# A change to a kernel

A Trainium2 kernel in Tile. Each change is traced through the code before it is run; then its result is given, and at the end why.

## The inputs

From the reference program:

~~~python
D_MODEL = 2048
BATCH = 1
SEQ = 512
DEPTH = 1
DEC_BATCH = 1
DEC_SEQ = 256
PAST_LEN = 128
MIX_WIDTH = D_MODEL
F_WIDTH = MIX_WIDTH // 2
F_GROUPS = 8
F_CH = F_WIDTH // F_GROUPS
A_WIDTH = MIX_WIDTH - F_WIDTH
HEAD_DIM = 64
N_Q_HEADS = A_WIDTH // HEAD_DIM
N_KV_HEADS = 4
GQA_GROUP = N_Q_HEADS // N_KV_HEADS
KV_WIDTH = N_KV_HEADS * HEAD_DIM
IN_WIDTH = F_WIDTH + A_WIDTH + 2 * KV_WIDTH
WINDOW = 128
BLOCK = 128
ROPE_THETA = 10000.0
D_FF = 4 * D_MODEL
EPS = 1e-6
NEG_INF = -1e30
kernel_name = "hymba_fnet_swa_encoder"
_drawn_inputs = setup_inputs
def setup_inputs(seed: int = 0) -> dict:
    key = jax.random.key(seed)
    ks = jax.random.split(key, 16)
    f32 = jnp.float32
    nrm = lambda k, shape, s: jax.random.normal(k, shape, f32) * s
    return {
        'x_prompt': nrm(ks[0], (BATCH, SEQ, D_MODEL), 1.0),
        'x_sample': nrm(ks[1], (DEC_BATCH, DEC_SEQ, D_MODEL), 1.0),
        'ln_mix_g': 1.0 + nrm(ks[2], (DEPTH, D_MODEL), 0.02),
        'w_in': nrm(ks[3], (DEPTH, D_MODEL, IN_WIDTH), D_MODEL ** -0.5),
        'w_fourier': nrm(ks[4], (DEPTH, F_GROUPS, F_CH, F_CH), F_CH ** -0.5),
        'attn_sink': nrm(ks[5], (DEPTH, N_Q_HEADS), 0.5),
        'out_norm_fourier_g': 1.0 + nrm(ks[6], (DEPTH, F_WIDTH), 0.02),
        'out_norm_attn_g': 1.0 + nrm(ks[7], (DEPTH, A_WIDTH), 0.02),
        'w_out': nrm(ks[8], (DEPTH, MIX_WIDTH, D_MODEL), MIX_WIDTH ** -0.5),
        'ln_mlp_g': 1.0 + nrm(ks[9], (DEPTH, D_MODEL), 0.02),
        'w_up': nrm(ks[10], (DEPTH, D_MODEL, D_FF), D_MODEL ** -0.5),
        'w_down': nrm(ks[11], (DEPTH, D_FF, D_MODEL), D_FF ** -0.5),
        'ln_final_g': 1.0 + nrm(ks[12], (D_MODEL,), 0.02),
    }
def setup_inputs(seed=0):
    import zlib
    import numpy as np
    out = dict(_drawn_inputs(seed))
    spreads = {}
    factors = {'attn_sink': 8.0,
     'out_norm_fourier_g': 5.141,
     'out_norm_attn_g': 5.351,
     'ln_mlp_g': 3.671,
     'ln_final_g': 2.914}
    for name, (base, spread) in spreads.items():
        noise = np.random.default_rng([zlib.crc32(name.encode()), seed]).standard_normal(out[name].shape)
        drawn = base * np.exp(spread * noise) if base else spread * noise
        out[name] = __import__('jax').numpy.asarray(drawn.astype(out[name].dtype))
    for name, factor in factors.items():
        out[name] = (out[name] * factor).astype(out[name].dtype)
    return out
~~~

## The kernel

This version passes the check below. Parts that the changes do not touch are left out, as marked.

~~~python
import heapq
import math
from contextlib import ExitStack
import numpy as np
import concourse.bass as bass
import concourse.tile as tile
from concourse import mybir
from concourse._compat import with_exitstack
F32 = mybir.dt.float32
F32R = mybir.dt.float32r
BF16 = mybir.dt.bfloat16
AF = mybir.ActivationFunctionType
ALU = mybir.AluOpType
AX = mybir.AxisListType
PSUM = bass.MemoryType.PSUM
DRAM = bass.MemoryType.DRAM
P = 128
D = 2048
SEQ = 512
DSEQ = 256
T = SEQ + DSEQ
NM = T // P
NK = D // P
DFF = 8192
NFF = DFF // P
FG = 8
NH = 16
NKV = 4
HD = 64
IN_W = 2560
EPS = 1e-6
HALF = T // 2
NEG = -1e30
@with_exitstack
def hybrid_encoder(ctx: ExitStack, tc: tile.TileContext, a: dict):
    nc = tc.nc
    ctx.enter_context(tc.manual_schedule(engines={mybir.EngineType.PE}))
    def f32(ap):
        return ap.bitcast(F32)
    cpool = ctx.enter_context(tc.tile_pool(name="cpool", bufs=1))
    wpool = ctx.enter_context(tc.tile_pool(name="wpool", bufs=1))
    dpool = ctx.enter_context(tc.tile_pool(name="dpool", bufs=1, space=DRAM))
    ident = cpool.tile([P, P], F32, tag="ident", name="ident")
    ones = cpool.tile([P, P], F32, tag="ones", name="ones")
    nc.vector.memset(ones[:], 1.0)
    mhalf = cpool.tile([P, 8], F32, tag="mhalf", name="mhalf")
    nc.vector.memset(mhalf[:], -0.5)
    def edge(pool):
        pool.tile([P, 56], F32, tag="edge", name="edge")
    def stat(name, w=NM):
        return cpool.tile([P, w], F32, tag=name, name=name)
    def split(hi, lo, src, scale=None):
        if scale is None:
            nc.scalar.activation(hi, src, AF.Copy)
            nc.vector.tensor_tensor(out=lo, in0=src, in1=f32(hi), op=ALU.subtract)
        else:
            nc.scalar.activation(hi, src, AF.Copy, scale=scale)
            nc.vector.scalar_tensor_tensor(
                out=lo, in0=src, scalar=scale, in1=f32(hi), op0=ALU.mult, op1=ALU.subtract
            )
    def wload(src, na, nb, pool=wpool, bufs=2):
        raw = pool.tile([P, na, nb], F32, tag="raw", name="raw", bufs=bufs)
        nc.sync.dma_start(raw[:], src)
        return raw
    def wsplit(raw, g=None):
        hi = wpool.tile(raw.shape, F32R, tag="wh", name="wh", bufs=4)
        lo = wpool.tile(raw.shape, F32R, tag="wl", name="wl", bufs=4)
        if g is None:
            split(hi[:], lo[:], raw[:])
        else:
            for i in range(raw.shape[1]):
                split(hi[:, i, :], lo[:, i, :], raw[:, i, :], g(i))
        return hi, lo
    def wpiece(src, na, nb, g=None):
        return wsplit(wload(src, na, nb), g)
    def rsqrt_of(out, ss, n, w, engine=nc.vector):
        engine.tensor_scalar(
            out=out, in0=ss, scalar1=1.0 / n, scalar2=EPS, op0=ALU.mult, op1=ALU.add
        )
        nc.gpsimd.tensor_tensor(out=out, in0=out, in1=mhalf[:, :w], op=ALU.pow)
    def x_rows(m):
        return a["x_prompt"][m * P : (m + 1) * P, :] if m < 4 else a["x_sample"][(m - 4) * P : (m - 3) * P, :]
    def out_rows(m):
        return a["y_prompt"][m * P : (m + 1) * P, :] if m < 4 else a["y_sample"][(m - 4) * P : (m - 3) * P, :]
# ... lines 85 to 88 left out
    zf_d = [dpool.tile([P, T], F32, tag=f"zf{i}", name=f"zf{i}") for i in range(FG)]
    zk_d = [dpool.tile([P, T], F32, tag=f"zk{i}", name=f"zk{i}") for i in range(2)]
    zq_d = [dpool.tile([2 * P, T], F32, tag=f"zq{i}", name=f"zq{i}") for i in range(NKV)]
    qr_d = [[dpool.tile([2 * P, T], F32, tag=f"q{c}{i}", name=f"q{c}{i}") for c in "hl"] for i in range(NKV - 1)]
    of_d = dpool.tile([FG * P, T], F32, tag="of", name="ofd")
    oa_d = [dpool.tile([NH * HD, P], F32, tag=f"oa{i}", name=f"oad{i}") for i in range(NM)]
    y1_d = [[dpool.tile([P, 512], F32, tag=f"y1_{m}_{n}", name=f"y1_{m}_{n}") for n in range(4)] for m in range(NM)]
    x1_d = [[dpool.tile([P, 512], F32, tag=f"x1_{m}_{n}", name=f"x1_{m}_{n}") for n in range(4)] for m in range(NM)]
    w1_d = {x: [[dpool.tile([P, 4, 256], F32, tag=f"{x}{g}{e}", name=f"{x}{g}{e}") for e in range(2)] for g in range(2)] for x in ("s1", "s2")}
    b11_d = [dpool.tile([P, 8, HALF], F32, tag=f"b11{o}", name=f"b11{o}") for o in "hl"]
    s_d = [[dpool.tile([P, 2, HALF], F32, tag=f"s{i}_{j}", name=f"sd{i}_{j}") for j in range(NFF // 4)] for i in range(7)]
    gall = cpool.tile([P, 3 * NK], F32, tag="gall", name="gall")
# ... lines 101 to 103 left out
    def transpose4(ps, src):
        for i in range(4):
            nc.tensor.transpose(ps[:, i * P : (i + 1) * P], src[:, i * P : (i + 1) * P], ident[:])
    def scale_rows(tmp_pool, ps, g, bufs=None):
        tmp = tmp_pool.tile([P, 4, P], F32, tag="tmp", name="tmp", bufs=bufs)
        gb = g.rearrange("p (k o) -> p k o", o=1).to_broadcast([P, 4, P])
        nc.vector.tensor_tensor(out=tmp[:], in0=ps[:].rearrange("p (k t) -> p k t", k=4), in1=gb, op=ALU.mult)
        return tmp
    def transpose_scale_split(ps, tmp_pool, src, g, hi, lo, bufs=None):
        transpose4(ps, src)
        split(hi, lo, scale_rows(tmp_pool, ps, g, bufs)[:])
    out_w = {o: [] for o in ((half, n) for half in range(2) for n in range(4))}
    out_seq = [(half, n, j) for half, n in out_w for j in range(4)]
    raws = {}
    def out_load(i):
        half, n, j = out_seq[i]
        k0 = half * 8 + 2 * j
        src = w_out[:, k0 : k0 + 2, n * 512 : (n + 1) * 512]
        if 4 <= i < 20 and j >= 2:
            raws[i] = ap_.tile([P, FG, P], F32, tag="ofr", name="raw", bufs=2)[:].rearrange("p (a b) t -> p a (b t)", a=2)
            nc.sync.dma_start(raws[i], src)
        else:
            raws[i] = wload(src, 2, 512)
    def out_split(i, more=True):
        half, n, j = out_seq[i]
        k0 = half * 8 + 2 * j
        out_w[half, n].append(wsplit(raws.pop(i), (lambda r: gcat[:, k0 + r : k0 + r + 1]) if half else None))
        if i >= 4:
            i += 4 if i + 4 < 20 or i < 18 else 2 if i >= 20 else len(out_seq)
        else:
            i += 2 if more else len(out_seq)
        if i < len(out_seq):
            out_load(i)
    of_raw = {}
    def load_of(m, tiles=None):
        of_raw[m] = tiles or [
            op.tile([P, FG, P], F32, tag=f"of{'hl'[m - 1]}-1", name="ofr")
            if m < 3 else ap_.tile([P, FG, P], F32, tag="ofr", name="ofr", bufs=2)
        ]
        for i, raw in enumerate(of_raw[m]):
            k = raw.shape[1]
            src = of_d[i * k * P : (i + 1) * k * P, m * P : (m + 1) * P]
            nc.sync.dma_start(raw[:], src.rearrange("(k p) t -> p k t", p=P))
    vctx = ExitStack()
    vp = vctx.enter_context(tc.tile_pool(name="vp", bufs=1, side="right", reuse_waits="tile"))
    vhl = vp.tile([P, NM, NKV, 2, HD], F32R, tag="vhl", name="vhl")
    edge(vp)
    kctx = ExitStack()
    with ExitStack() as ph:
        hp = ph.enter_context(tc.tile_pool(name="hp", bufs=1, reuse_waits="tile"))
        pp = ph.enter_context(tc.tile_pool(name="pp1", bufs=6, space=PSUM))
        xr = [[hp.tile([P, 8, HALF], F32, tag=f"xr{k}{t}", name=f"xr{k}{t}") for t in range(2)] for k in range(2)]
        xs = [hp.tile([P, 2, 8, HALF], F32R, tag=f"xs{i}", name=f"xs{i}") for i in range(2)]
        rb = hp.tile([P, T], F32, tag="rb", name="rb")
# ... lines 158 to 163 left out
        def load7(n):
# ... lines 165 to 168 left out
            for i, x in enumerate(terms7.get(s, (s,))[:2]):
                if n < 2 or i > 0:
                    raw = wpool.tile([P, 4, 256], F32, tag="raw", name="raw", bufs=2)
                else:
                    raw = hq["p"].tile([P, 4, 256], F32, tag="wr", name="wr", bufs=5)
# ... lines 174 to 180 left out
        def sum7(n):
            if n >= NP7:
                return
            s, g, e = names7[n // 4], n // 2 % 2, n % 2
            if s in terms7:
                x, y = raw7[n]
                nc.vector.tensor_tensor(out=x[:], in0=x[:], in1=y[:], op=terms7[s][2])
                if s in w1_d:
                    nc.gpsimd.dma_start(w1_d[s][g][e][:], x[:])
        def high7(n):
            if n >= NP7:
                return
            x = raw7[n][0]
            wh = wpool.tile([P, 4, 256], F32R, tag="wh", name="wh", bufs=4)
            nc.scalar.activation(wh[:], x[:], AF.Copy)
            w7[n] = wh
        def low7(n):
            if n >= NP7:
                return
            x, wh = raw7.pop(n)[0], w7[n]
            wl = wpool.tile([P, 4, 256], F32R, tag="wl", name="wl", bufs=4)
            nc.vector.tensor_tensor(out=wl[:], in0=x[:], in1=f32(wh[:]), op=ALU.subtract)
            w7[n] = (wh, wl)
        def product7(n):
# ... lines 205 to 208 left out
            if e == 0 and opens:
                for r in range(2):
                    tag, bufs = ("f", 2) if bank == "Y" and g == 1 else ("ps", 6)
                    ps7[bank, g, r] = pp.tile([P, 512], F32, tag=tag, name="p7", bufs=bufs)
# ... lines 213 to 221 left out
        def out7(n):
# ... lines 223 to 228 left out
            for r in range(2):
# ... lines 230 to 233 left out
                else:
                    z = hq["p"].tile([P, HALF], F32, tag=f"z{c}{t}", name="z7", bufs=2 if how else 4)
# ... lines 236 to 241 left out
        def part(x, e):
            return x if x.shape[1] == 4 else x[:, 4 * e : 4 * e + 4]
        def xsum(out, x, y, e):
            nc.vector.tensor_tensor(out=part(out, e), in0=part(x, e), in1=part(y, e), op=ALU.subtract)
        def xhigh(hi, x, e):
            nc.scalar.activation(part(hi, e), part(x, e), AF.Copy)
        def xlow(lo, x, hi, e):
            nc.vector.tensor_tensor(out=part(lo, e), in0=part(x, e), in1=f32(part(hi, e)), op=ALU.subtract)
        (b11, b12), (b21, b22) = [[x[:] for x in row] for row in xr]
        (h0, l0), (h1, l1) = [[x[:, o] for o in range(2)] for x in xs]
        fx = {}
        def place(x, k, t):
            fx[x] = hp.tile([P, 8, HALF], F32R, tag=f"xr{k}{t}", name=f"xf{k}{t}")[:]
        def difference(e):
            fx["d"] = hq["p"].tile([P, 4, HALF], F32, tag="d7", name="d7")[:]
            xsum(fx["d"], b22, b12, e)
        def second_block():
            place("h12", 0, 0)
            place("l12", 1, 1)
        def first_block():
            place("h11", 0, 1)
            place("l11", 1, 0)
            for x, d in (("h11", 0), ("l11", 1)):
                nc.sync.dma_start(f32(fx[x]), b11_d[d][:])
        high_at, low_at = {}, {}
        def step(at, n, fn):
            at.setdefault(n, []).append(fn)
# ... lines 269 to 290 left out
        with tc.tile_pool(name="xp", bufs=2, reuse_waits="tile") as xp:
            wv = [xp.tile([P, 4, 256], F32, tag="raw", name="raw", bufs=4) for _ in range(4)]
            places = xs[1][:].rearrange("p o k t -> p (o k t)").rearrange("p (r o i t) -> p r o i t", r=6, o=2, i=4)
            places = [places[:, i] for i in range(6)]
            places += [xp.tile([P, 2, 4, P], F32R, tag="vt", name="vt", bufs=2)[:] for _ in range(2)]
            xhl = {}
            def load_x(m):
                xt = xp.tile([P, D], F32, tag="xt", name=f"xt{m}", bufs=3)
                if m < 2:
                    for q in range(4):
                        qs = slice(q * 512, (q + 1) * 512)
                        nc.sync.dma_start(xt[:, qs], x_rows(m)[:, qs])
                else:
                    nc.sync.dma_start(xt[:], x_rows(m))
                return xt
            def row_norm(m, xt):
                nc.scalar.activation(xt[:], xt[:], AF.Square, accum_out=ss0[:, m : m + 1])
                rsqrt_of(r0[:, m : m + 1], ss0[:, m : m + 1], D, 1, nc.gpsimd)
            def v_proj(m, between=None):
                pv = pp.tile([P, 512], F32, tag="ps", name="pv")
# ... lines 311 to 324 left out
                pg = pv[:, :256].rearrange("p (g d) -> p g d", g=NKV)
                return lambda: split(vhl[:, m, :, 0, :], vhl[:, m, :, 1, :], pg, r0[:, m : m + 1])
            def row_scale(m):
                dg = xp.tile([P, P], F32, tag="dg", name="dg", bufs=1)
                nc.gpsimd.tensor_scalar(
                    out=dg[:], in0=ident[:], scalar1=r0[:, m : m + 1], scalar2=1.0, op0=ALU.mult, op1=ALU.mult
                )
                pb = pp.tile([P, 512], F32, tag="f", name="pb", bufs=2)
                nc.tensor.matmul(pb[:, :P], ones[:], dg[:], start=True, stop=True)
                nc.scalar.copy(rb[:, m * P : (m + 1) * P], pb[:, :P])
            def load_wv(j):
                nc.sync.dma_start(wv[j][:], w_in[:, 4 * j : 4 * j + 4, IN_W - 256 :])
            gt = xp.tile([2 * 32, P], F32, tag="gt", name="gt", bufs=1)
            def load_gains(r, *names, queue=nc.sync):
                for x in names:
                    n = a[x].shape[0] // P
                    queue.dma_start(gt[r : r + n, :], a[x].rearrange("(k p) -> k p", p=P))
                    r += n
            def gains(r, n, c0):
                pg = pp.tile([P, 512], F32, tag="f", name="pg", bufs=2)
                nc.tensor.transpose(pg[:, :n], gt[r : r + n, :], ident[r : r + n, r : r + n])
                nc.vector.tensor_scalar(out=gall[:, c0 : c0 + n], in0=pg[:, :n], scalar1=1.0, scalar2=None, op0=ALU.mult)
# ... lines 347 to 354 left out
            def four(m):
                pts = [pp.tile([P, 512], F32, tag="ps", name="pt") for _ in range(4)]
                for j in range(4):
                    transpose4(pts[j], xts[m][:, j * 512 : (j + 1) * 512])
                    if m == 0 and j == 0:
                        gains(0, NK, 0)
                return pts
            def evacuate(m, pts, js, between=lambda: None):
# ... lines 363 to 378 left out
                for j in js:
                    hi, lo, raw = made[j]
                    nc.scalar.activation(hi, raw, AF.Copy)
                for j in js:
                    hi, lo, raw = made[j]
                    nc.vector.tensor_tensor(out=lo, in0=raw, in1=f32(hi), op=ALU.subtract)
            def split_wv(j):
                wv[j] = wsplit(wv[j])
            def idle(n):
                pw = pp.tile([P, 512], F32, tag="f", name="pw", bufs=2)
                for i in range(n):
                    nc.tensor.matmul(pw[:, :P], ones[:], ones[:], start=True, stop=True)
# ... lines 391 to 430 left out
        with tc.tile_pool(name="hq", bufs=1, reuse_waits="tile") as hq["p"], tc.manual_schedule(
# ... lines 432 to 450 left out
        zp = ph.enter_context(tc.tile_pool(name="zp", bufs=2, reuse_waits="tile"))
        fctx = ExitStack()
        fp = fctx.enter_context(tc.tile_pool(name="fp", bufs=1, reuse_waits="tile"))
        cc = fp.tile([P, 2, P], F32, tag="cc", name="cc")
        nc.sync.dma_start(cc[:], a["c_chan"])
        tabh = fp.tile([P, 4, 256], F32R, tag="tabh", name="tabh")
        tabl = fp.tile([P, 4, 256], F32R, tag="tabl", name="tabl")
        for i in range(2):
            tab = fp.tile([P, 2, 256], F32, tag="zf", name="tab", bufs=2)
            nc.sync.dma_start(tab[:], a["c_pos"][:, 2 * i : 2 * i + 2, :])
            split(tabh[:, 2 * i : 2 * i + 2, :], tabl[:, 2 * i : 2 * i + 2, :], tab[:])
        ssf = fp.tile([P, T], F32, tag="ssf", name="ssf")
        fst = {}
        def load_group(g):
            wf = fp.tile([P, P], F32, tag="wf", name="wf", bufs=2)
            nc.sync.dma_start(wf[:], a["w_fourier"][g])
            z = fp.tile([P, T], F32, tag="zf", name="zf", bufs=2)
            nc.sync.dma_start(z[:], zf_d[g][:])
            fst[g] = (z, wf)
        def fold(g):
            z, wf = fst.pop(g)
            nc.vector.tensor_tensor(out=z[:], in0=z[:], in1=rb[:], op=ALU.mult)
            pc = pp.tile([P, 512], F32, tag="f", name="pc", bufs=2)
            cw = fp.tile([P, 2, 2, P], F32R, tag="cw", name="cw", bufs=2)
            for i in range(2):
                nc.tensor.matmul(pc[:, i * P : (i + 1) * P], cc[:, i, :], wf[:], start=True, stop=True)
            split(cw[:, 0], cw[:, 1], pc[:, :256].rearrange("p (s d) -> p s d", s=2))
            e = fp.tile([P, 320], F32, tag="fe", name="fe")
            o = fp.tile([P, 256], F32, tag="fo", name="fo")
            s = fp.tile([P, 6, P], F32, tag="fs", name="fs")
# ... lines 481 to 495 left out
            sh = fp.tile([P, 6, P], F32R, tag="sh", name="sh")
            sl = fp.tile([P, 6, P], F32R, tag="sl", name="sl")
            split(sh[:], sl[:], s[:])
            ah = fp.tile([P, 6, P], F32R, tag="ah", name="ah")
            al = fp.tile([P, 6, P], F32R, tag="al", name="al")
            fst[g] = (sh, sl, cw, ah, al)
        def stage1(g, b):
            sh, sl, cw, ah, al = fst[g]
            pa = pp.tile([P, 512], F32, tag="f", name="pa", bufs=2)
            if b == 0:
# ... lines 506 to 509 left out
                t = fp.tile([P, 2, P], F32, tag="ft", name="ft")
                nc.scalar.copy(t[:], v[:, :, 1, :])
                nc.vector.tensor_tensor(out=t[:], in0=v[:, :, 0, :], in1=t[:], op=ALU.add)
                split(ah[:, 0:2, :], al[:, 0:2, :], t[:])
                return
            for q in range(2):
# ... lines 516 to 523 left out
            v = bass.AP(v.tensor, v.offset, [v.ap[0], [step, 2], [1, P]])
            split(ah[:, 2 * b : 2 * b + 2, :], al[:, 2 * b : 2 * b + 2, :], v)
            if b == 1:
                split(ah[0:1, 2, :], al[0:1, 2, :], pa[0:1, 0:128])
            elif b == 2:
                split(ah[0:1, 5, :], al[0:1, 5, :], pa[0:1, 256:384])
        def stage2(g):
            ah, al = fst.pop(g)[3:]
            pe = pp.tile([P, 512], F32, tag="f", name="pe", bufs=2)
            pz = pp.tile([P, 512], F32, tag="f", name="pz2", bufs=2)
# ... lines 534 to 537 left out
            of = fp.tile([P, T], F32, tag="of", name="of")
# ... lines 539 to 544 left out
            else:
                sq = fp.tile([P, T], F32, tag="zf", name="sq", bufs=2)
# ... lines 547 to 550 left out
        def fourier_norm():
            ps_r = pp.tile([P, 512], F32, tag="f", name="ps_r", bufs=2)
            for m in range(NM):
                nc.tensor.matmul(ps_r[:, m : m + 1], ssf[:, m * P : (m + 1) * P], ones[:, 0:1], start=True, stop=True)
            rsqrt_of(r1[:], ps_r[:, :NM], FG * P, NM)
            fctx.close()
        kt = {}
        def open_attention():
            kp = kt["kp"] = kctx.enter_context(tc.tile_pool(name="kp", bufs=1, side="right", reuse_waits="tile"))
            for name, shape, src in (
                ("mask", [P, 384], a["c_mask"]), ("cosr", [P, T], a["c_cos"]), ("sinr", [P, T], a["c_sin"]),
                ("sink", [P, 64], a["attn_sink"].partition_broadcast(P)),
            ):
                kt[name] = kp.tile(shape, F32, tag=name, name=name)
                nc.sync.dma_start(kt[name][:, : src.shape[1]], src)
            kt["kdh"] = kp.tile([P, NKV, T], F32R, tag="kdh", name="kdh")
            kt["kdl"] = kp.tile([P, NKV, T], F32R, tag="kdl", name="kdl")
        def rotate(x, y, t0, engine=nc.gpsimd):
            shape = x.shape
            cb, sb = (
                kt[c][: shape[0], t0].rearrange("p (o t) -> p o t", o=1).to_broadcast(shape) for c in ("cosr", "sinr")
            )
            engine.tensor_tensor(out=y, in0=y, in1=sb, op=ALU.mult)
            nc.vector.tensor_tensor(out=x, in0=x, in1=cb, op=ALU.mult)
            nc.vector.tensor_tensor(out=x, in0=x, in1=y, op=ALU.add)
        def rows2(src, s):
            t0 = slice(s * HALF, (s + 1) * HALF)
            x, y = (kt["kp"].tile([P, 1, 512], F32, tag=c, name=c, bufs=n)[:, :, :HALF] for c, n in (("rx", 2), ("ry", 2)))
            z = src[:, t0].rearrange("p (o t) -> p o t", o=1)
            nc.sync.dma_start(x, z)
            for r in range(0, P, 64):
                nc.sync.dma_start(y[r : r + 32], z[r + 32 : r + 64])
                nc.sync.dma_start(y[r + 32 : r + 64], z[r : r + 32])
            rotate(x, y, t0)
            return x[:, 0, :], t0
        def keys(i, s):
            x, t0 = rows2(zk_d[i], s)
            kdh, kdl = kt["kdh"], kt["kdl"]
            for r in range(2):
                g, rs = 2 * i + r, slice(r * HD, (r + 1) * HD)
                for h in (slice(0, 64), slice(64, 128)):
                    nc.scalar.activation(kdh[h, g, t0], x[rs], AF.Copy)
                for h in (slice(0, 64), slice(64, 128)):
                    nc.vector.tensor_tensor(out=kdl[h, g, t0], in0=x[rs], in1=f32(kdh[rs, g, t0]), op=ALU.subtract)
        def queries(g, i, s):
            rs = slice(i * P, (i + 1) * P)
            x, t0 = rows2(zq_d[g][rs], s)
            hi = kt["kp"].tile([P, HALF], F32R, tag="rh", name="rh", bufs=2)
            split(hi[:], x, x, HD ** -0.5)
            nc.scalar.dma_start(qr_d[g][0][rs, t0], f32(hi[:]))
            nc.scalar.dma_start(qr_d[g][1][rs, t0], x)
        units = [(b, g) for b in range(NM) for g in range(NKV)]
        state = {}
        def load_q(u):
            b, g = units[u]
            t0 = slice(b * P, (b + 1) * P)
            rows = lambda src: src[:, t0].rearrange("(h d) t -> d h t", d=HD)
            x = kt["kp"].tile([P, 4, P], F32, tag="rx", name="rx", bufs=2)
            state[u] = {"x": x}
            if g < NKV - 1:
                nc.sync.dma_start(x[0:64], rows(qr_d[g][0]))
                nc.sync.dma_start(x[64:128], rows(qr_d[g][1]))
                return
            y = kt["kp"].tile([P, 4, P], F32, tag="ry", name="ry", bufs=2)
            nc.sync.dma_start(x[0:64], rows(zq_d[g]))
            nc.sync.dma_start(y[0:32], rows(zq_d[g])[32:64])
            nc.sync.dma_start(y[32:64], rows(zq_d[g])[0:32])
            state[u]["y"] = y
        def rotate_q(u):
            b, g = units[u]
            if g == NKV - 1:
                rotate(state[u]["x"][:HD], state[u].pop("y")[:HD], slice(b * P, (b + 1) * P), nc.vector)
        def split_q(u):
            x = state[u].pop("x")
            qs = state[u]["qs"] = kt["kp"].tile([P, 4, P], F32R, tag="qs", name="qs", bufs=2)
            if units[u][1] < NKV - 1:
                nc.scalar.activation(qs[:], x[:], AF.Copy)
                return
            nc.scalar.activation(qs[0:64], x[0:64], AF.Copy, scale=HD ** -0.5)
            nc.vector.scalar_tensor_tensor(
                out=qs[64:128], in0=x[0:64], scalar=HD ** -0.5, in1=f32(qs[0:64]), op0=ALU.mult, op1=ALU.subtract
            )
        todo = {}
        def after(piece, fn):
            todo.setdefault(piece, []).append(fn)
        for g in range(FG):
            p0 = 1 + g
            after(p0 - 1, lambda g=g: load_group(g))
            after(p0, lambda g=g: fold(g))
            for b in range(3):
                after(p0 + 1 + b // 2 * 0.5, lambda g=g, b=b: stage1(g, b))
            after(p0 + 2, lambda g=g: stage2(g))
        after(10.5, fourier_norm)
        after(11, open_attention)
        jobs = [lambda i=i, s=s: keys(i, s) for i in range(2) for s in range(2)]
        jobs += [lambda g=g, i=i, s=s: queries(g, i, s) for g in range(NKV - 1) for i in range(2) for s in range(2)]
        for i, fn in enumerate(jobs):
            after(11 + 0.5 * i, fn)
        for u in range(2):
            after(17 + u, lambda u=u: (load_q(u), split_q(u)))
        after(18.5, lambda: load_of(0, [kt["kp"].tile([P, 4, P], F32, tag="ry", name="ofr", bufs=2) for _ in range(2)]))
# ... lines 652 to 656 left out
        def piece_load(p):
            if p < n_in:
                j, c0 = p % 4, cols[p // 4]
                in_raw[p] = wload(w_in[:, 4 * j : 4 * j + 4, c0 : c0 + 256], 4, 256)
            elif p < n_in + 2:
                out_load(p - n_in)
        def piece_split(p):
            if p < n_in:
                in_w[p] = wsplit(in_raw.pop(p))
                piece_load(p + 2)
            else:
                out_split(p - n_in, p - n_in < 2)
# ... lines 669 to 673 left out
        for piece in range(n_in):
# ... lines 675 to 677 left out
            if j == 0:
                ps = [[pp.tile([P, 512], F32, tag="ps", name="pz") for _ in range(2)] for _ in range(2)]
            piece_split(piece + 1)
            wh, wl = in_w.pop(piece)
            for c in range(2):
# ... lines 683 to 696 left out
                if j == 3:
                    zs = zp.tile([P, T], F32, tag="zs", name="zs")
# ... lines 699 to 709 left out
    op = out_ctx.enter_context(tc.tile_pool(name="op", bufs=1, reuse_waits="tile"))
    att = ExitStack()
    ap_ = att.enter_context(tc.tile_pool(name="att", bufs=2, reuse_waits="tile"))
    pp3 = att.enter_context(tc.tile_pool(name="pp3", bufs=1, space=PSUM, reuse_waits="tile"))
    mask, sink, kdh, kdl = (kt[c] for c in ("mask", "sink", "kdh", "kdl"))
    def key_blocks(b):
        lo, hi = (0, 3) if b < 4 else (4, 5)
        return max(lo, b - 1), min(hi, b + 1)
    def qk(u, heads):
        b, g = units[u]
        k0, k1 = key_blocks(b)
        nk = (k1 - k0 + 1) * P
        st = state[u]
        for h in heads:
            s = tiles.pop("s", None) or pp3.tile([P, 512], F32, tag="s", name="s", bufs=3)
            st[f"s{h}"] = s
            for n, kd in enumerate((kdl, kdh)):
                nc.tensor.matmul(s[:, :nk], st["qs"][:, h, :], kd[:, g, k0 * P : k0 * P + nk], start=(n == 0), stop=(n == 1))
    def row_max(u, heads):
        b, g = units[u]
# ... lines 730 to 733 left out
        if heads[0] == 0:
            for x, w in (("mx", 4), ("nm", 4), ("rs", 4), ("es", 4), ("p", 4 * 384)):
                st[x] = ap_.tile([P, w], F32, tag=x, name=x)
# ... lines 737 to 748 left out
    def exps(u, heads):
        b, g = units[u]
        k0, k1 = key_blocks(b)
        nk = (k1 - k0 + 1) * P
        st = state[u]
        for h in heads:
            nc.scalar.activation(
                st["p"][:, h, :nk], st["p"][:, h, :nk], AF.Exp, bias=st["nm"][:, h : h + 1],
                accum_out=st["rs"][:, h : h + 1],
            )
        if heads[-1] == 3:
            nc.scalar.activation(st["es"][:], st["es"][:], AF.Exp)
    def normalize(u):
        k0, k1 = key_blocks(units[u][0])
        nk = (k1 - k0 + 1) * P
        st = state[u]
        rs, es, p = st["rs"], st["es"], st["p"]
        nc.vector.tensor_tensor(out=rs[:], in0=rs[:], in1=es[:], op=ALU.add)
        nc.vector.reciprocal(out=rs[:], in_=rs[:])
        for h in range(4):
            nc.gpsimd.tensor_scalar(
                out=p[:, h, :nk], in0=p[:, h, :nk], scalar1=rs[:, h : h + 1], scalar2=1.0, op0=ALU.mult, op1=ALU.mult
            )
        st["pt"] = {}
    def trans(u, kb):
# ... lines 774 to 777 left out
        pt = tiles.pop("t", None) or pp3.tile([P, 512], F32, tag="t", name="t", bufs=3)
        for h in range(4):
            nc.tensor.transpose(pt[:, h * P : (h + 1) * P], st["p"][:, h, kb * P : (kb + 1) * P], ident[:])
        th = ap_.tile([P, 512], F32R, tag="th", name="th", bufs=4)
        tl = ap_.tile([P, 512], F32R, tag="tl", name="tl", bufs=4)
# ... lines 783 to 785 left out
    def pv(u, kb):
# ... lines 787 to 791 left out
        if kb == 0:
            st["o"] = pp3.tile([P, 512], F32, tag="t", name="o", bufs=3)
# ... lines 794 to 801 left out
        if last:
            os = ap_.tile([HD, 4 * P], F32, tag="os", name="os", bufs=2)
            def copy():
                nc.scalar.copy(os[:], o[HD:, :])
                later(t_os, finish)
            def finish():
                nc.vector.tensor_tensor(out=os[:], in0=o[:HD, :], in1=os[:], op=ALU.add)
                later(t_put, put)
            def put():
                nc.scalar.dma_start(
                    oa_d[b][g * 256 : (g + 1) * 256, :].rearrange("(h d) t -> d h t", d=HD),
                    os[:].rearrange("p (h t) -> p h t", h=4),
                )
# ... lines 815 to 817 left out
    def oa_tiles(m):
        oa[m] = [
            op.tile([P, 8, P], F32R, tag=f"of{c}{m - 1}", name=f"oa{c}{m}") for c in "hl"
        ] + [op.tile([P, P], F32, tag=f"sr{m}", name="sr")]
    def load_oa(m, when=lambda dt, fn: fn(), spare=None):
        oa_tiles(m)
        oh, ol, sr = oa[m]
        if spare is None:
            raws = [op.tile([P, 4, P], F32, tag="oar", name="oar", bufs=2)[:] for _ in range(2)]
        else:
            raws = spare
        for i, raw in enumerate(raws):
            nc.sync.dma_start(raw, oa_d[m][i * 512 : (i + 1) * 512, :].rearrange("(k p) t -> p k t", p=P))
        def parts_of(i):
            split(oh[:, 4 * i : 4 * i + 4, :], ol[:, 4 * i : 4 * i + 4, :], raws[i])
        def squares():
            for raw in raws:
                nc.scalar.activation(raw, raw, AF.Square)
            nc.gpsimd.tensor_tensor(out=raws[1], in0=raws[1], in1=raws[0], op=ALU.add)
        def reduce():
            nc.vector.tensor_reduce(out=sr[:], in_=raws[1].rearrange("p k t -> p t k"), op=ALU.add, axis=AX.X)
# ... lines 839 to 847 left out
    def at(t, fn):
        clock[1] += 1
        heapq.heappush(events, (t, clock[1], fn))
    def later(dt, fn):
        at(clock[0] + dt, fn)
    def run_events(t):
        while events and events[0][0] <= t:
            clock[0], _, fn = heapq.heappop(events)
            fn()
    for u in range(len(units)):
# ... lines 858 to 864 left out
        if u + 2 < len(units):
            at(t - 3, lambda u=u: load_q(u + 2))
            at(t - 3 + t_rot, lambda u=u: rotate_q(u + 2))
            at(t - 3 + t_split, lambda u=u: split_q(u + 2))
        for kb in range(3):
            at(t + t_trans + d_trans * kb, lambda u=u, kb=kb: trans(u, kb))
# ... lines 871 to 874 left out
    def split_of(m):
        for i, raw in enumerate(of_raw[m]):
            w = raw.shape[1]
            hi, lo = (ofs[m][o][:, w * i : w * i + w, :] for o in range(2))
            split(hi, lo, raw[:])
        if m == 3:
            load_of(5)
    def proj_slot(outs, pieces, step=lambda k: None, late=0):
        for k in range(8):
            wh, wl = pieces[k // 2]
            for ps, lh, ll in outs:
                for n, (l, w) in enumerate(((lh, wh), (lh, wl), (ll, wh))):
                    if n == 2 and k < late:
                        continue
                    nc.tensor.matmul(ps, l(k), w[:, k % 2, :], start=(k == 0 and n == 0), stop=(k == 7 and n == 2))
                for kk in range(late if k == late - 1 else 0):
                    nc.tensor.matmul(ps, ll(kk), pieces[kk // 2][0][:, kk % 2, :], start=False, stop=False)
            step(k)
    load_of(1)
    ofs = [[op.tile([P, FG, P], F32R, tag=f"of{c}{m}", name=f"of{c}{m}") for c in "hl"] for m in range(NM)]
# ... lines 895 to 897 left out
        at(t, lambda i=i: out_load(i))
# ... lines 899 to 905 left out
    with tc.manual_schedule(engines={mybir.EngineType.SP, mybir.EngineType.Activation, mybir.EngineType.DVE, mybir.EngineType.Pool}):
        tiles = {"s": pp3.tile([P, 512], F32, tag="s", name="s", bufs=3), "t": pp3.tile([P, 512], F32, tag="t", name="t", bufs=3)}
        run_events(-0.5)
        for n in range(4):
            for m in range(NM):
                ps = pp3.tile([P, 512], F32, tag="mm", name="pm", bufs=2)
# ... lines 912 to 916 left out
                xc = ap_.tile([P, 512], F32, tag="xc", name="xc", bufs=2)
# ... lines 918 to 924 left out
    tp = tctx.enter_context(tc.tile_pool(name="tp", bufs=1, side="right", reuse_waits="tile"))
    xf = tp.tile([P, 7, 2, 4, HALF], F32R, tag="xf", name="xf")
    edge(tp)
    xq_d = dpool.tile([P, 4, 4, HALF], F32, tag="xq", name="xq")
    x2_d = [dpool.tile([P, 2, 4, HALF], F32, tag=f"x2_{i}", name=f"x2_{i}") for i in range(7)]
    bctx = ExitStack()
    bp = bctx.enter_context(tc.tile_pool(name="bp", bufs=1, side="right", reuse_waits="tile"))
    def x1_transpose(pt, n, mp, yp):
        for s in range(2):
            transpose4(pt[:, s, :], yp[:, s, :])
    def x1_factors(pt, n, mp, when=lambda dt, fn: fn()):
        cx = bp.tile([P, 8, 2, P], F32, tag="cx", name="cx", bufs=2)
# ... lines 937 to 949 left out
        for i, (f, c, w) in enumerate(((0, 0, 2), (2, 3, 5))):
            hi, lo = (xf[:, f : f + w, o, k0 : k0 + 2, ts] for o in range(2))
            when(u_hi * i, lambda hi=hi, c=c, w=w: nc.scalar.activation(hi, cx[:, c : c + w], AF.Copy))
            when(
                u_hi * i + u_lo, lambda hi=hi, lo=lo, c=c, w=w: nc.vector.tensor_tensor(
                    out=lo, in0=cx[:, c : c + w], in1=f32(hi), op=ALU.subtract
                )
            )
    NG = DFF // 512
    steps = (("a11", 0, "X"), ("a12", 1, "Z"), ("s2", 5, "X"), ("s1", 3, "Y"), ("s3", 4, "X"), ("s4", 2, "Y"), ("a22", 6, "X"))
    first_of = {"X": 0, "Z": 1, "Y": 3}
    a21_d = [dpool.tile([P, 2, HALF], F32, tag=f"a21_{g}", name=f"a21_{g}") for g in range(NG)]
    p_d = [[dpool.tile([P, 2, HALF], F32, tag=f"p{q}_{g}", name=f"pd{q}_{g}") for g in range(NG)] for q in range(4)]
# ... lines 963 to 965 left out
    def up_load(u, name):
        if u >= len(units):
            return
        kh, g = units[u]
        c, par = int(name[1]) - 1, int(name[2]) - 1
        pool, tag, bufs = (wpool, "raw", 2) if c == 0 else (up, "ur", 4)
        raw = pool.tile([P, 4, 256], F32, tag=tag, name="ur", bufs=bufs)
        c0 = g * 512 + c * 256
        nc.sync.dma_start(raw[:], w_up[:, 8 * kh + par : 8 * kh + 8 : 2, c0 : c0 + 256])
        uw[u, name] = raw
    def up_sum(u, s):
        name = steps[s][0]
        op_ = lambda out, x, y, op: nc.vector.tensor_tensor(out=uw[u, out][:], in0=uw[u, x][:], in1=uw[u, y][:], op=op)
        if s == 1:
            uw[u, "s1"] = up.tile([P, 4, 256], F32, tag="sx", name="sx", bufs=2)
            op_("s1", "a21", "a22", ALU.add)
        elif s == 2:
            uw[u, "s2"] = up.tile([P, 4, 256], F32, tag="sx", name="sx", bufs=2)
# ... lines 984 to 990 left out
    def up_high(u, s):
        raw = uw[u, steps[s][0]]
        wh = wpool.tile([P, 4, 256], F32R, tag="wh", name="wh", bufs=4)
        nc.scalar.activation(wh[:], raw[:], AF.Copy)
        ux[u, s] = (raw, wh)
    def up_low(u, s):
        raw, wh = ux[u, s]
        wl = wpool.tile([P, 4, 256], F32R, tag="wl", name="wl", bufs=4)
        nc.vector.tensor_tensor(out=wl[:], in0=raw[:], in1=f32(wh[:]), op=ALU.subtract)
        ux[u, s] = (wh, wl)
    def up_product(u, s):
        kh, g = units[u]
        _, f, bank = steps[s]
        if s == first_of[bank]:
            ups[u, bank] = pp.tile([P, 2, 512], F32, tag="ps", name="pu")
# ... lines 1006 to 1017 left out
    def up_tile(u, q, load=False):
        o = uo[u, q] = up.tile([P, 2, HALF], F32, tag="o", name="o", bufs=8)
        if load:
            nc.gpsimd.dma_start(o[:], p_d[q][units[u][1]][:])
        return o
    def up_take(u, q, bank, how):
        src = ups[u, bank][:, :, :HALF]
        if how == "copy":
            nc.scalar.activation(up_tile(u, q)[:], src, AF.Copy)
        else:
            o = uo[u, q][:]
            nc.vector.tensor_tensor(out=o, in0=src, in1=o, op=ALU.add)
    def up_put(u, q):
        nc.scalar.dma_start(p_d[q][units[u][1]][:], uo.pop((u, q))[:])
    def up_relu2(u, q, dst):
        o = uo[u, q][:]
        nc.scalar.activation(o, o, AF.Relu)
        nc.scalar.activation(o, o, AF.Square)
        if dst:
            nc.scalar.dma_start(dst[units[u][1]][:], o)
    def up_left(u, i, x, y, op):
        sm = uo[u, {6: C22, 4: C11}[i]] if u == len(units) - 1 and i in (4, 6) else up.tile([P, 2, HALF], F32, tag="sm", name="sm", bufs=3)
        nc.vector.tensor_tensor(out=sm[:], in0=uo[u, x][:], in1=uo[u, y][:], op=op)
        (nc.gpsimd if u == len(units) - 1 else nc.scalar).dma_start(s_d[i][units[u][1]][:], sm[:])
    def up_out(u, s):
        if units[u][0] == 0:
            q, bank, how = ((C11, "X", "copy"), (C11, "Z", "add"), (C12, "X", "copy"), (C22, "Y", "copy"), (C22, "X", "add"), (C12, "Y", "add"), (C21, "X", "copy"))[s]
            up_take(u, q, bank, how)
            if s in (1, 4, 5, 6) and u < NG - 1:
                up_put(u, q)
            return
        q, bank = ((C11, "X"), (C11, "Z"), (C12, "X"), (C22, "Y"), (C22, "X"), (C12, "Y"), (C21, "X"))[s]
        up_take(u, q, bank, "add")
        if s in (1, 4, 5, 6):
            up_relu2(u, q, {C11: s_d[2], C22: s_d[3], C12: a21_d}.get(q))
    def up_after(u, s):
        if u < 0 or units[u][0] == 0:
            return
        if s == 0:
            up_left(u, 0, C11, C22, ALU.add)
        elif s == 3:
            up_left(u, 5, C12, C11, ALU.subtract)
        elif s == 4:
            up_left(u, 6, C21, C22, ALU.subtract)
            up_left(u, 4, C11, C21, ALU.add)
            for q in range(4):
                del uo[u, q]
    def up_step(u, s):
        q = 7 * u + s
        at = lambda d: divmod(q + d, 7)
# ... lines 1068 to 1086 left out
        if i in (0, 1):
            if (i, o) == (0, 0):
                right.append(up_ctx.enter_context(tc.tile_pool(name="xs", bufs=2, side="right", reuse_waits="tile")))
            if o == 0:
                right[1].append(right[2].tile([P, 2, 4, HALF], F32R, tag="xs", name="xs"))
# ... lines 1092 to 1099 left out
    def x2_load(i):
        for c in range(2):
            xq[i, c] = up.tile([P, 2, HALF], F32, tag="o", name="xq", bufs=8)
            nc.gpsimd.dma_start(xq[i, c][:], xq_d[:, 2 * c : 2 * c + 2, i, :])
    def x2_sums(i):
        ta, tb = (up.tile([P, 2, HALF], F32, tag="o", name="xt", bufs=8) for _ in range(2))
        qa, qb = xq.pop((i, 0)), xq.pop((i, 1))
        sub = lambda out, x, y: nc.vector.tensor_tensor(out=out, in0=x, in1=y, op=ALU.subtract)
        sub(ta[:, 0], qb[:, 0], qa[:, 0])
        sub(ta[:, 1], qb[:, 1], qb[:, 0])
        sub(tb[:, 0], qb[:, 1], ta[:, 0])
        sub(tb[:, 1], qa[:, 1], tb[:, 0])
        xq[i] = [((0, 1), qa[:]), ((2,), qb[:, 1:2]), ((3, 4), ta[:]), ((5, 6), tb[:])]
    def x2_split(i):
        fs, src = xq[i].pop(0)
        hi, lo = (up.tile([P, 2, HALF], F32R, tag="sm", name="xhl", bufs=3) for _ in range(2))
        split(hi[:, : len(fs)], lo[:, : len(fs)], src)
        for j, f in enumerate(fs):
            for o, x in enumerate((hi, lo)):
                nc.gpsimd.dma_start(x2_d[f][:, o, i, :], f32(x[:, j]))
    x2_jobs = {}
# ... lines 1121 to 1127 left out
    with tc.tile_pool(name="pp4", bufs=1, space=PSUM, reuse_waits="tile") as pq, tc.manual_schedule(
        engines={mybir.EngineType.Activation, mybir.EngineType.DVE, mybir.EngineType.Pool, mybir.EngineType.SP}
    ):
        yps = {}
        def turn_loads(half):
            n, mp = divmod(half, 3)
            if half:
                yp = op.tile([P, 2, 512], F32, tag=f"of{'hl'[half % 2]}5", name="yp")[:]
# ... lines 1136 to 1139 left out
            for s, m in enumerate((mp, mp + 3)):
                nc.sync.dma_start(yp[:, s, :], y1_d[m][n][:])
                pool, tag, bufs = ((bp, "xr", 1), (op, "oar", 2))[s]
                xr = pool.tile([P, 4, P], F32, tag=tag, name="xr", bufs=bufs)
                nc.sync.dma_start(xr[:].rearrange("p k t -> p (k t)"), x_rows(m)[:, n * 512 : (n + 1) * 512])
                xrs.append(xr)
            def add():
                for s, xr in enumerate(xrs):
                    nc.gpsimd.tensor_tensor(
                        out=yp[:, s, :], in0=yp[:, s, :], in1=xr[:].rearrange("p k t -> p (k t)"), op=ALU.add
                    )
            at(max(8 * half + u_xr, clock[0]), add)
        def row_factors(mp):
            pr = pq.tile([P, 512], F32, tag="pr", name="pr", bufs=2)
            for m in (mp, mp + 3):
                nc.tensor.matmul(pr[:, m : m + 1], oa[m][2][:], ones[:, 0:1], start=True, stop=True)
            for m in (mp, mp + 3):
                rsqrt_of(r2[:, m : m + 1], pr[:, m : m + 1], NH * HD, 1)
        def x1_rows(n, mp, yp, outs):
            t = 24 * n + 8 * mp + 8
            rows = list(zip((mp, mp + 3), outs))
            def sums():
                for s, (m, ps) in enumerate(rows):
                    nc.vector.scalar_tensor_tensor(
                        out=yp[:, s, :], in0=ps, scalar=r2[:, m : m + 1], in1=yp[:, s, :], op0=ALU.mult, op1=ALU.add
                    )
            def squares():
                for s, (m, ps) in enumerate(rows):
                    nc.scalar.activation(ps, yp[:, s, :], AF.Square, accum_out=ssx[:, m * 4 + n : m * 4 + n + 1])
                    nc.scalar.dma_start(x1_d[m][n][:], yp[:, s, :])
            def factors():
                pt = pq.tile([P, 2, 512], F32, tag="pt", name="ptx", bufs=1)
                x1_transpose(pt, n, mp, yp)
                later(u_cx, lambda: x1_factors(pt, n, mp, later))
# ... lines 1174 to 1181 left out
        spare = bp.tile([P, 8, 2, P], F32, tag="cx", name="cx", bufs=2)
# ... lines 1183 to 1194 left out
        for n in range(4):
            pieces = out_w[1, n]
            for mp in range(3):
                outs = []
                half = 3 * n + mp
                pm = pq.tile([P, 2, 512], F32, tag="mm", name="pm", bufs=2)
# ... lines 1201 to 1207 left out
    pp = ctx.enter_context(tc.tile_pool(name="pp5", bufs=4, space=PSUM, reuse_waits="tile"))
    manual = ctx.enter_context(tc.manual_schedule(engines={mybir.EngineType.Activation, mybir.EngineType.DVE}))
    pts = [(pp.tile([P, 2, 512], F32, tag="ps", name="ptx"), n, mp) for n, mp, _ in pending]
# ... lines 1211 to 1216 left out
    up = up_ctx.enter_context(tc.tile_pool(name="up", bufs=1, reuse_waits="tile"))
# ... lines 1218 to 1235 left out
    def down_piece(k, q, h, keep=False):
        kk = k % HP
        apart = kk // 4 == (0 if (q, h) == (1, 1) else 1 if (q, h, keep) == (0, 0, True) else -1)
        if apart and kk % 4 < 2:
            raw = wpool.tile([P, 1024], F32, tag="raw", name="rw", bufs=2)
        elif apart:
            raw = ep["p"].tile([P, 1024], F32, tag="re", name="re", bufs=2)
        else:
            raw = ep["p"].tile([P, 1024], F32, tag="rd", name="rd", bufs=16)
        r0 = (4 * (k // 2) + 2 * q + k % 2) * P
        nc.sync.dma_start(raw[:], a["w_down"][r0 : r0 + P, h * 1024 : (h + 1) * 1024])
        return raw
# ... lines 1248 to 1262 left out
    def square(m, n):
        jk = ep["p"].tile([P, 512], F32, tag="jk", name="jk", bufs=1)
        nc.scalar.activation(jk[:], acc4(m, n), AF.Square, accum_out=ssy[:, m * 4 + n : m * 4 + n + 1])
    def gains(m, n):
        nc.vector.tensor_tensor(
            out=acc4(m, n), in0=acc4(m, n), in1=ep["gf"][:, n * 512 : (n + 1) * 512], op=ALU.mult
        )
    def take(src, r, c0, sign=1):
        w = src.shape[1]
        y = acc[r][c0 // 1024][:, c0 % 1024 : c0 % 1024 + w]
        nc.vector.scalar_tensor_tensor(
            out=y, in0=src, scalar=(rm if sign > 0 else nrm)[:, r : r + 1], in1=y, op0=ALU.mult, op1=ALU.add
        )
    def last_rows(u, ps):
# ... lines 1277 to 1279 left out
        jk = ep["p"].tile([P, 512], F32, tag="jk", name="jk", bufs=1)
# ... lines 1281 to 1285 left out
        pq = pp.tile([P, 2, 512], F32, tag="ps", name="pdq")
# ... lines 1287 to 1314 left out
    def row_factor(m):
        nc.vector.tensor_reduce(out=ry[:, m : m + 1], in_=ssy[:, m * 4 : m * 4 + 4], op=ALU.add, axis=AX.X)
        rsqrt_of(ry[:, m : m + 1], ry[:, m : m + 1], D, 1)
    def put(m, q, gained, queue=nc.sync):
        y = acc4(m, q)
        if gained:
            nc.scalar.activation(y, y, AF.Copy, scale=ry[:, m : m + 1])
        else:
            nc.vector.scalar_tensor_tensor(
                out=y, in0=y, scalar=ry[:, m : m + 1], in1=ep["gf"][:, q * 512 : (q + 1) * 512], op0=ALU.mult, op1=ALU.mult
            )
        queue.dma_start(out_rows(m)[:, q * 512 : (q + 1) * 512], y)
# ... lines 1327 to 1335 left out
    def factor_tile(u, what):
        dt = F32R if what in ("sh", "sl") else F32
        if u == 0:
            return up.tile([P, 2, HALF], dt, tag="o", name="o" + what, bufs=8)
        return ep["p"].tile([P, 2, HALF], dt, tag=what, name=what, bufs=2 if what == "s2" else 3)
    def loads(u):
        kh, i, j = dunits[u]
        g = kh * HP // 2 + j
        srcs = [x[g] for x in left_terms.get(i, (s_d[i],))]
        ss = [factor_tile(u, what) for what, _ in zip(("sr", "s2"), srcs)]
        for x, src in zip(ss, srcs):
            nc.sync.dma_start(x[:], src[:])
        parts[u] = [ss, [right_load(i, kh * HP + 2 * j + q) for q in range(2)]]
    def sums(u):
# ... lines 1350 to 1354 left out
        for t, o in ws:
            if o is not None:
                add(t, o, ALU.subtract if i in (2, 3) else ALU.add)
            wh = wpool.tile([P, 1024], F32R, tag="wh", name="wh", bufs=4)
            wl = wpool.tile([P, 1024], F32R, tag="wl", name="wl", bufs=4)
# ... lines 1360 to 1365 left out
    def lows(u):
        (sh, sl, sr), whl = parts[u]
        for wh, wl, t in whl:
            nc.vector.tensor_tensor(out=wl[:], in0=t[:], in1=f32(wh[:]), op=ALU.subtract)
        nc.vector.tensor_tensor(out=sl[:], in0=sr[:], in1=f32(sh[:]), op=ALU.subtract)
# ... lines 1371 to 1388 left out
    HP = NFF // 4
    kept, parts, ep = {}, {}, {}
    dunits = [(kh, i, j) for kh in range(2) for i in order for j in range(HP // 2)]
    UL = len(units) - 1
# ... lines 1393 to 1406 left out
    ps = [pp.tile([P, 2, 512], F32, tag="ps", name="pd") for _ in range(3)]
# ... lines 1408 to 1416 left out
    epool = ep["p"] = ctx.enter_context(tc.tile_pool(name="ep", bufs=1, reuse_waits="tile"))
    hold = lambda tag, n, dt=F32: epool.tile([P, 2, HALF] if tag != "re" else [P, 1024], dt, tag=tag, name=tag, bufs=n)
    hold("re", 2)
    hold("sr", 3)
    epool.tile([P, 512], F32, tag="jk", name="jk")
    acc = [[None, None] for m in range(NM)]
    for i in range(2 * NM):
# ... lines 1424 to 1426 left out
        acc[i // 2][i % 2] = epool.tile([P, 1024], F32, tag=f"acc{i}", name=f"acc{i}")
    acc4 = lambda m, n: acc[m][n // 2][:, n % 2 * 512 : (n % 2 + 1) * 512]
    ep["gf"] = epool.tile([P, D], F32, tag="gf", name="gf")
# ... lines 1430 to 1433 left out
    for u, (kh, i, j) in enumerate(dunits):
        if j == 0 and u > 0:
            ps = [pp.tile([P, 2, 512], F32, tag="ps", name="pd") for _ in range(3)]
# ... lines 1437 to 1450 left out
        def evacuate(m, ns=None, i=i, ps=ps):
            for r, c, sign in results[i]:
                x, y = acc[3 * r + m][c][:], ps[m]
                if ns is not None:
                    x, y = x[:, ns * 512 : (ns + 1) * 512], y[:, ns * 512 : (ns + 1) * 512]
                sc = rm if sign > 0 else nrm
                nc.vector.scalar_tensor_tensor(
                    out=x, in0=y, scalar=sc[:, 3 * r + m : 3 * r + m + 1], in1=x, op0=ALU.mult, op1=ALU.add
                )
# ... lines 1460 to 1520 left out
_INS = [
# ... lines 1522 to 1524 left out
_OUTS = {"y_prompt": (SEQ, D), "y_sample": (DSEQ, D)}
def kernel(**inputs):
# ... lines 1527 to 1535 left out
    for name, v in given.items():
        v = np.ascontiguousarray(v)
        arrays[f"in_{name}"] = v
        aps[name] = nc.dram_tensor(f"in_{name}", v.shape, mybir.dt.from_np(v.dtype), kind="ExternalInput").ap()
    for name, shape in _OUTS.items():
        aps[name] = nc.dram_tensor(f"out_{name}", shape, F32, kind="ExternalOutput").ap()
# ... lines 1542 to 1547 left out
~~~

## The check

Each version is built for the chip and then run in the instruction-level simulator with its race detector on. The run must end, and the outputs must be finite and agree with the reference within bounds. A version can fail by a data race, a semaphore race, a deadlock, NaN or inf, wrong values, a read of memory that it has not written, or a refusal by the build. The simulator fills memory that was never written with NaN and refuses most reads of bytes that still belong to an earlier tile. Tile gives a tile its slot at its first write; tiles of one tag take their slots in the order in which the code first writes them, while other ready work may be reordered; a deadlock over slots is found when the kernel is built.

## Change 1, to the kernel above

~~~diff
--- before.py
+++ after.py
@@ -595,10 +595,11 @@
         def queries(g, i, s):
             rs = slice(i * P, (i + 1) * P)
             x, t0 = rows2(zq_d[g][rs], s)
-            hi = kt["kp"].tile([P, HALF], F32R, tag="rh", name="rh", bufs=2)
-            split(hi[:], x, x, HD ** -0.5)
-            nc.scalar.dma_start(qr_d[g][0][rs, t0], f32(hi[:]))
-            nc.scalar.dma_start(qr_d[g][1][rs, t0], x)
+            hi = kt["kp"].tile([P, 512], F32R, tag="qs", name="rh", bufs=2)[:, :HALF]
+            lo = kt["kp"].tile([P, HALF], F32, tag="rl", name="rl", bufs=2)
+            split(hi, lo[:], x, HD ** -0.5)
+            nc.scalar.dma_start(qr_d[g][0][rs, t0], f32(hi))
+            nc.scalar.dma_start(qr_d[g][1][rs, t0], lo[:])
         units = [(b, g) for b in range(NM) for g in range(NKV)]
         state = {}
         def load_q(u):
@@ -647,7 +648,7 @@
         for i, fn in enumerate(jobs):
             after(11 + 0.5 * i, fn)
         for u in range(2):
-            after(17 + u, lambda u=u: (load_q(u), split_q(u)))
+            after(18.5 + 0.5 * u, lambda u=u: (load_q(u), split_q(u)))
         after(18.5, lambda: load_of(0, [kt["kp"].tile([P, 4, P], F32, tag="ry", name="ofr", bufs=2) for _ in range(2)]))
         dst = [zk_d[i][:] for i in range(2)]
         dst += [zq_d[i // 2][(i % 2) * P : (i % 2 + 1) * P, :] for i in range(8)]
~~~

### Trace

1. Inventory. Hunk 1, `queries`: `hi` moves from tag `rh` ([P, HALF], 2 slots) to a [:, :HALF] view of a [P, 512] F32R tile of tag `qs` (2 slots). The low part goes from `x` in place to a new tile `lo`, tag `rl`, [P, HALF] F32, 2 slots. Both stores to `qr_d[g][0]` and `qr_d[g][1]` change their sources. Hunk 2: the pair `load_q(u), split_q(u)` for u = 0, 1 moves from keys 17 and 18 to 18.5 and 19.

2. Space in pool `kp`. HALF = 384, so `rh` took 2 x 1536 = 3072 bytes per partition and `rl` takes 2 x 1536 = 3072. The `qs` tile in `split_q` is [P, 4, P], 2048 bytes, equal to [P, 512]. The printed lines show no other use of `rh`, so the sum is unchanged.

3. Operands. `hi` is now already an access pattern. `split(hi, lo[:], x, HD ** -0.5)` runs `nc.scalar.activation(hi, src, AF.Copy, scale=scale)` on [128, 384] in and out. The vector op then takes in0 = `x` and in1 = `f32(hi)`, both SBUF and starting at partition 0, with output `lo[:]` of [128, 384]. The Trainium skill's two-quadrant hazard for VectorE needs different start quadrants; here they are equal. `f32(hi)` in the store bitcasts the same view, 384 four-byte elements to `qr_d[g][0][rs, t0]`, also 128 x 384. Shapes and dtypes agree.

4. Are unwritten bytes read? Columns 384..511 of the `qs` tile stay unwritten in `queries`, but the subtract and the store read only the :HALF view. `split_q` for g < 3 writes all of `qs[:]` from `x[:]`; for g = 3 it writes halves 0:64 and 64:128. No reader meets the tail before a write.

5. Values. Formerly `x` was overwritten with scale*x - hi and stored; now `lo` receives the same expression and is stored. `load_q` puts `qr_d[g][0]` in rows 0:64 and `qr_d[g][1]` in 64:128, unchanged. Nothing reads `x` afterwards in `queries`.

6. Could shared `qs` slots deadlock? Unit tiles are held until `qk`, in attention after the pieces, so a `hi` queued behind two unit tiles would wait on matmuls that PE reaches only later. Count the jobs: 2 x 2 = 4 keys, then 3 x 2 x 2 = 12 queries, i = 0..15, at 11 + 0.5 i. Queries i = 4 lands at 13, i = 12 at 17, i = 15 at 18.5. The old keys 17 and 18 would have put unit tiles ahead of later `hi` tiles; the new ones do not if the order inside 18.5 is right. `after` appends to a list, the jobs loop runs before the unit loop, and `load_of(0)` is appended after that. So 18.5 holds queries(2,1,1), then unit 0, then `load_of`; 19 holds unit 1.

7. Slots by hand: `hi` numbers 0..11 alternate over 2 slots; number 2 waits for number 0's subtract and store, which depend on nothing later. The unit 0 tile is the 13th and waits for `hi` 10; the unit 1 tile is the 14th and waits for `hi` 11. The next `qs` is unit 2, waiting on `qk(0)` as the event loop arranges. The chain only points backwards.

8. `rx` and `ry`. `rx` order becomes queries i = 15, unit 0, unit 1; each is freed by its split. Units 0 and 1 have g = 0, 1 < 3, so they take no `ry`. `load_of(0)` takes two `ry` tiles after query 15's `y`, whose last reader is `rotate`; as before, no later `queries` wants `ry`.

9. Does key 19 run? `dst` has 2 + 8 = 10 entries; two are covered per column group of 4 pieces, giving 5 groups and pieces 0..19. The calls that drain `todo` are in left-out lines; integer keys such as 11 and half keys such as 18.5 are used already, and 19 is an integer within range. The exact draining is not settled by the print.

10. Data order in DRAM: `load_q(0)` reads `qr_d[0]`, stored by jobs 4..7 (13 to 14.5), and `load_q(1)` reads `qr_d[1]`, jobs 8..11 (15 to 16.5). Both are traced earlier, so the reads wait for tracked stores. A Trainium skill page, on DMA, says two DMAs on one engine are not ordered; the needed completion wait is generated from the tracked accesses to these tiles.

11. Weighing. No fault followed from any step. The riskiest new access is the `hi` write in slots shared with the long-held unit tiles; `after(18.5 + 0.5 * u, ...)`, registered after the jobs loop, closes it. The remaining doubt is the unseen draining of key 19. The version is expected to pass.

Verdict before the run: it passes the check (chance of passing: 91 in 100).

### Result

The version passed the check.

## Why change 1 passed

A near version deadlocked:

~~~text
DeadlockException: Deadlock detected!
Tile rh_4119 (needed by I-4121, InstActivation from kernel.py::57) is waiting for a slot of tag 'qs' of pool 'kp' (bufs=2); all of that tag's slots are held by qs_3986, qs_4077.
Tile raw_4133 (needed by I-4134, InstDMACopy from kernel.py::63) is waiting for a slot of tag 'raw' (without tag= or offset=, a tile's tag is its name) of pool 'wpool' (bufs=2); all of that tag's slots are held by raw_3992, raw_4083.
If the tiles on a line above must be live at the same time, raise bufs= for their tag or give some of them another tag.
  line 1543, in kernel: with tile.TileContext(nc) as tc:
~~~

From that version to this one:

~~~diff
--- before.py
+++ after.py
@@ -649,5 +649,5 @@
             after(11 + 0.5 * i, fn)
         for u in range(2):
-            after(17 + u, lambda u=u: (load_q(u), split_q(u)))
+            after(18.5 + 0.5 * u, lambda u=u: (load_q(u), split_q(u)))
         after(18.5, lambda: load_of(0, [kt["kp"].tile([P, 4, P], F32, tag="ry", name="ofr", bufs=2) for _ in range(2)]))
         dst = [zk_d[i][:] for i in range(2)]
~~~

Rule, from the code and the message: tag `qs` has `bufs=2`, and its tiles take slots in first-write order. The risk is a short-lived `rh` tile queued behind two unit tiles, which stay live until the attention's `qk` reads `st["qs"]`, after the piece loop.

The twelve `queries` jobs sit at keys 13 to 18.5. With `after(18.5 + 0.5 * u, ...)`, registered after the jobs loop, the job at 18.5 precedes unit 0 within that key and unit 1 follows at 19. All twelve `rh` tiles therefore come first, and each is freed by its own subtract and store.

The near version differs in that one line, with `17 + u`. Unit 0 then follows job 12 at 17, jobs 13 and 14 pass through the other slot, and unit 1 follows job 14 at 18. Job 15, `queries(2, 1, 1)` at 18.5, finds both slots taken: "held by qs_3986, qs_4077", waited for by `rh_4119`. Its activation is the first write, so the piece pipeline probably stalls behind it; the waiting `raw_4133` fits. The kernel before change 1 also had `17 + u`, but there `hi` had its own tag `rh`, so unit tiles could not block it.

On a chip. No chip run of this version is shown, and a pass in the simulator leaves that open.

The trace in hindsight. The forecast was right. Steps 6 and 7 decided it: they placed jobs 12 and 15 at 17 and 18.5, saw that the old keys put unit tiles ahead of later `hi` tiles, and let the 13th and 14th `qs` tiles wait only on `hi` 10 and 11. The near run confirms that danger. Step 9 rested on the left-out draining lines; the pass settles that key 19 is served, since units 0 and 1 must have been loaded for right values.

To carry over. When a short-lived tile is moved onto a tag whose tiles are held until a later phase, list the tag's first writes in order and check that no short-lived one needed before that phase comes after enough long-held ones to fill `bufs`.
